# A change to a kernel

A Trainium2 kernel in Tile. Each change is traced through the code before it is run; then its result is given, and at the end why.

## The inputs

From the reference program:

~~~python
D_MODEL = 1024
BATCH = 1
SEQ = 128
DEPTH = 2
DEC_BATCH = 1
DEC_SEQ = 512
PAST_LEN = 128
GRID_W = 64
N_EVEN = (DEPTH + 1) // 2
N_ODD = DEPTH // 2
D_FF = 2816
N_MOD = 9
A_HEADS = 4
A_DK = 128
A_DV = 128
A_W = A_HEADS * A_DK
B_HEADS = 4
B_DK = 64
B_DV = 128
B_QK = B_HEADS * B_DK
B_V = B_HEADS * B_DV
GATE_RANK = 16
GLA_TAU = 16.0
CHUNK = 64
AB_SPLIT = (A_W, A_W, A_W, A_W, A_W, B_QK, B_QK, B_V, B_V, GATE_RANK, GATE_RANK)
AB_IN = sum(AB_SPLIT)
AB_OUT = A_W + B_V
C_HEADS = 16
C_KV_HEADS = 4
C_GROUPS = C_HEADS // C_KV_HEADS
C_HEAD_DIM = 64
C_Q = C_HEADS * C_HEAD_DIM
C_KV = C_KV_HEADS * C_HEAD_DIM
C_SPLIT = (C_Q, C_KV, C_KV)
C_IN = C_Q + 2 * C_KV
WINDOW = 128
BLOCK = 128
ROPE_AXIS_DIM = C_HEAD_DIM // 2
ROPE_FREQS = ROPE_AXIS_DIM // 2
ROPE_BASE = 10000.0
ALPHA = (2.0 * DEPTH) ** 0.25
BETA = (8.0 * DEPTH) ** -0.25
LN_EPS = 1e-5
RMS_EPS = 1e-6
NEG_BIG = -1e30
kernel_name = "hybrid_hgrn2_gla_swa_prefix_dit_step"
~~~

The reference program's inputs, by name, type and shape:

~~~text
x_prompt: float32 [1, 128, 1024]
x_sample: float32 [1, 512, 1024]
state_hgrn: float32 [1, 1, 2, 4, 128, 128]
state_gla: float32 [1, 1, 2, 4, 64, 128]
cache_k: float32 [1, 1, 128, 4, 64]
cache_v: float32 [1, 1, 128, 4, 64]
c: float32 [1, 1024]
c_ctx: float32 [1024]
w_mod: float32 [2, 1024, 9216]
b_mod: float32 [2, 9216]
ln_g: float32 [2, 3, 1024]
ln_b: float32 [2, 3, 1024]
ffn_w1: float32 [2, 2, 1024, 2816]
ffn_w3: float32 [2, 2, 1024, 2816]
ffn_w2: float32 [2, 2, 2816, 1024]
w_in_ab: float32 [1, 1024, 4128]
hgrn_lb: float32 [2, 2, 512]
gla_gate_up: float32 [1, 2, 16, 256]
gla_gate_b: float32 [1, 2, 256]
norm_a: float32 [1, 128]
norm_b: float32 [1, 128]
w_out_ab: float32 [1, 1024, 1024]
w_qkv_c: float32 [1, 1024, 1536]
sink_c: float32 [1, 16]
w_out_c: float32 [1, 1024, 1024]
~~~

## The kernel

This version passes the check below. Parts that the changes do not touch are left out, as marked.

~~~python
import math
from contextlib import ExitStack, nullcontext
import numpy as np
import concourse.bass as bass
import concourse.tile as tile
from concourse import mybir
from concourse._compat import with_exitstack
F32 = mybir.dt.float32
F32R = mybir.dt.float32r
BF16 = mybir.dt.bfloat16
U8 = mybir.dt.uint8
AF = mybir.ActivationFunctionType
ALU = mybir.AluOpType
AX = mybir.AxisListType
P = 128
D = 1024
KT = D // P
NTT = 5
NTOK = NTT * P
FF = 2816
FT = FF // P
ALPHA = 4.0 ** 0.25
LN_EPS = 1e-5
RMS_EPS = 1e-6
DOWN = {1: (0, 1), 3: (2,), 4: (3, 4), 6: (5, 6), 8: (7, 8), 10: (9, 10)}
DOWN_DIRECT = {4: (0, 1, 2, 3), 9: (4, 5, 6, 7, 8), 10: (9, 10)}
PLAIN = 2
HALF = NTOK // 2
NCH = NTOK // 64
@with_exitstack
def tile_backbone(ctx, tc, A):
    nc = tc.nc
    PS = bass.MemoryType.PSUM
    const = ctx.enter_context(tc.tile_pool(name="const", bufs=1))
    xp = ctx.enter_context(tc.tile_pool(name="xp", bufs=1))
    hp = ctx.enter_context(tc.tile_pool(name="hp", bufs=1))
    gp = ctx.enter_context(tc.tile_pool(name="gp", bufs=1))
    lnp = ctx.enter_context(tc.tile_pool(name="lnp", bufs=2))
    rawp = ctx.enter_context(tc.tile_pool(name="rawp", bufs=2))
    wp = ctx.enter_context(tc.tile_pool(name="wp", bufs=4))
    sm = ctx.enter_context(tc.tile_pool(name="sm", bufs=4))
    pst = ctx.enter_context(tc.tile_pool(name="pst", bufs=2, space=PS))
    def cload(name, shape, src, dt=F32):
        t = const.tile(shape, dt, name=name)
        nc.gpsimd.dma_start(t, src)
        return t
    self32 = lnp.tile([4, 2, P], F32, tag="hf", name="self32")
    nc.sync.dma_start(self32, A["sel"])
    ident = cload("ident", [P, P], A["ident"])
    x = [xp.tile([P, D], F32, name=f"x{t}") for t in range(NTT)]
    sel = const.tile([4, 2, P], F32R, name="sel")
    nc.scalar.copy(sel, self32)
    mhalf = const.tile([P, 8], F32, name="mhalf")
# ... lines 54 to 56 left out
    modc = [const.tile([P, 2, 72], F32, name=f"modc{l}") for l in range(2)]
    state = {}
    def after_pow(on=True):
        return tc.issue_after(state["pow"]) if on and "pow" in state else nullcontext()
    def pow_mhalf(dst, src, n):
        state["pow"] = nc.gpsimd.tensor_tensor(dst, src, mhalf[:, 0:n], op=ALU.pow).ins
    def split(raw, dst):
        nc.scalar.copy(dst[:, 0], raw)
        nc.vector.tensor_tensor(dst[:, 1], raw, dst[:, 0].bitcast(F32), op=ALU.subtract)
    def wunit(src, pool=None):
        raw = rawp.tile([P, D], F32, tag="raw", name="raw")
        nc.sync.dma_start(raw, src)
        w = (pool or wp).tile([P, 2, D], F32R, tag="w", name="w")
        split(raw, w)
        return w
    def mm3(out, lhi, llo, rhi, rlo, start, stop, **kw):
        nc.tensor.matmul(out, lhi, rhi, start=start, stop=False, **kw)
        nc.tensor.matmul(out, lhi, rlo, start=False, stop=False, **kw)
        nc.tensor.matmul(out, llo, rhi, start=False, stop=stop, **kw)
    hcur = {}
    def new_h():
        hcur["h"] = hp.tile([P, 2, KT, NTOK], F32R, tag="h", name="h")
    def mod_dot(l, ch, raw, cb, mp, vs=(0, 1)):
        for v in vs:
            j = mp.tile([P, D], BF16, tag="junk", name="junk")
            nc.vector.scalar_tensor_tensor(j, raw, 1.0, cb[v], op0=ALU.mult, op1=ALU.mult,
                                           accum_out=modc[l][:, v, ch:ch + 1])
    def mod_chunk(l, ch, cb, mp):
        raw = lnp.tile([P, D], F32, tag="hf", name="mraw")
        with after_pow():
            nc.sync.dma_start(raw, A["wmod"][l, ch])
        mod_dot(l, ch, raw, cb, mp)
    def mod_part_done(l, part):
        sl = slice(part * 8, part * 8 + 8)
        for v in range(2):
            nc.vector.tensor_tensor(modc[l][:, v, sl], modc[l][:, v, sl], bmod[:, l, sl], op=ALU.add)
    def gate_tile(l, part, half, pool=None):
        g = gp.tile([P, 2, D], F32, tag="gate", name="gate")
        gs = sm.tile([P, 8, 2, 2], F32R, tag="gs", name="gs", bufs=1)
# ... lines 96 to 99 left out
        for q in range(2):
            if pool is None:
                row = lnp.tile([4, 512], F32R, tag="hf", name="grow")
            else:
                row = pool.tile([4, 512], F32R, tag="junk", name="grow")
            pt = pst.tile([4, 512], F32, tag="t", name="gpt")
# ... lines 106 to 109 left out
            for v in range(2):
                ps = pst.tile([P, 512], F32, tag="t", name="gps")
# ... lines 112 to 114 left out
    abc = [const.tile([P, 2, 2, KT], F32, name=f"abc{i}") for i in range(2)]
    def affine_cols(i, l, part_shift, part_scale, ln):
        ab = abc[i]
        for v in range(2):
            s = modc[l][:, v, part_scale * 8:part_scale * 8 + 8]
            sh = modc[l][:, v, part_shift * 8:part_shift * 8 + 8]
            gcol, bcol = lncol[:, 0, ln], lncol[:, 1, ln]
            nc.vector.scalar_tensor_tensor(ab[:, v, 0], s, 1.0, gcol, op0=ALU.add, op1=ALU.mult)
            nc.vector.scalar_tensor_tensor(ab[:, v, 1], s, 1.0, bcol, op0=ALU.add, op1=ALU.mult)
            nc.vector.tensor_tensor(ab[:, v, 1], ab[:, v, 1], sh, op=ALU.add)
        return ab
    def to_hidden(t, src, ab, quarters=(0, 1)):
        v = 1 if t == 4 else 0
        h = hcur["h"]
        sl = slice(t * P, (t + 1) * P)
        hf = lnp.tile([P, KT, P], F32, tag="hf", name="hf")
        for q in quarters:
            ps = pst.tile([P, 4, P], F32, tag="t", name="trps")
# ... lines 133 to 146 left out
    def ln_rows(ln, pool, tag, bufs):
        rows = []
        for i in range(2):
            t = pool.tile([P, D], F32, tag=tag, name="lnbc", bufs=bufs)
            nc.gpsimd.dma_start(t, A["lnrow"][ln, i].unsqueeze(0).to_broadcast([P, D]))
            rows.append(t)
        return rows
    stats = {}
    def half_stats(t, dh):
        if t not in stats:
            stats[t] = sm.tile([P, 2, 6], F32, tag=f"bst{t}", name=f"bst{t}", bufs=1)
        nc.vector.bn_stats(stats[t][:, dh], x[t][:, dh * 512:(dh + 1) * 512])
    def layer_norm(t, ab, rows=None, out=None, hidden=True):
        xt = x[t]
        mv = sm.tile([P, 2], F32, tag="mv", name="mv")
        ve = sm.tile([P, 1], F32, tag="ve", name="ve")
# ... lines 163 to 165 left out
        else:
            nm = sm.tile([P, 1], F32, tag="nmr", name="nmr")
            j = rows[2].tile([P, D], BF16, tag="junk", name="junk")
# ... lines 169 to 171 left out
            j = rows[2].tile([P, D], BF16, tag="junk", name="junk")
            nc.scalar.activation(j, xt, AF.Square, bias=nm, accum_out=mv[:, 1:2])
            nc.vector.tensor_scalar(ve, mv[:, 1:2], 1.0 / D, LN_EPS, op0=ALU.mult, op1=ALU.add)
        rs = sm.tile([P, 1], F32, tag="rs", name="rs")
        pow_mhalf(rs, ve, 1)
        if out is None:
            nm = sm.tile([P, 1], F32, tag="nmr", name="nmr")
# ... lines 179 to 197 left out
    def ln_affine(ln):
        rows = {}
        def one(i, t):
            if i not in rows:
                rows[i] = lnp.tile([P, D], F32, tag="hf", name="lnbc")
                nc.sync.dma_start(rows[i], A["lnrow"][ln, i].unsqueeze(0).to_broadcast([P, D]))
            for h in range(2):
                sl = slice(h * 512, h * 512 + 512)
                nc.vector.tensor_tensor(x[t][:, sl], x[t][:, sl], rows[i][:, sl], op=(ALU.mult, ALU.add)[i])
        return [lambda i=i, t=t: one(i, t) for i in range(2) for t in range(NTT)]
    def fold(t, dh, ps, gate, first, last, eng=None):
        sl = slice(dh * 512, dh * 512 + 512)
        v = 1 if t == 4 else 0
        tmp = sm.tile([P, 512], F32, tag="ftmp", name="ftmp", bufs=2)
        state["dve"] = nc.vector.tensor_tensor(tmp, ps, gate[:, v, sl], op=ALU.mult).ins
        if first:
            nc.vector.scalar_tensor_tensor(x[t][:, sl], x[t][:, sl], ALPHA, tmp, op0=ALU.mult, op1=ALU.add)
        else:
            (eng or nc.vector).tensor_tensor(x[t][:, sl], x[t][:, sl], tmp, op=ALU.add)
        if last:
            half_stats(t, dh)
    def start(cp, gq, psu, raws, product):
        early = {(0, 4): 0, (1, 1): 1, (1, 2): 2}
        crow = lnp.tile([4, D], F32, tag="hf", name="crow")
        nc.sync.dma_start(crow, A["crow"])
        cc = sm.tile([P, KT, 2], F32, tag="cc", name="cc", bufs=1)
        nc.scalar.dma_start(cc, A["ccol"])
        flat = [wp.tile([P, 2, D], F32R, tag="w", name="wst").rearrange("p a b -> p (a b)") for _ in range(4)]
        flat += [gq.tile([P, 2 * 2 * NTOK], F32R, tag="g", name="gst")[:, :2 * D] for _ in range(4)]
# ... lines 227 to 241 left out
        for v in range(2):
            t = cp.tile([P, D], F32, tag="cb", name="cb", bufs=2)
            for q in range(2):
                ps = psu.tile([P, 512], F32, tag="u", name="cbps")
# ... lines 246 to 251 left out
        for q in range(2):
            ps = psu.tile([P, 512], F32, tag="u", name="mps")
# ... lines 254 to 259 left out
            row = lnp.tile([2, 512], F32, tag="hf", name="mrow")
            nc.scalar.copy(row, ps[0:2])
            pt = pst.tile([P, 4, 2], F32, tag="t", name="mpt")
# ... lines 263 to 276 left out
    lbr = const.tile([P, 2, 2, 4], F32, name="lbr")
    nc.gpsimd.dma_start(lbr, A["hgrn_lb"])
    lb = const.tile([P, 2, 2, 4], F32, name="lb")
    mx = sm.tile([P, 2, 4], F32, tag="lbm", name="lbm")
# ... lines 281 to 288 left out
    def ffn_direct(li, gate_spec, fillers, nxt, ln):
        with ExitStack() as c2:
            rawp2 = c2.enter_context(tc.tile_pool(name="rawp2", bufs=2))
            gq = c2.enter_context(tc.tile_pool(name="gq", bufs=6))
            et = c2.enter_context(tc.tile_pool(name="et", bufs=2))
            cp = c2.enter_context(tc.tile_pool(name="cp", bufs=1))
            psu = c2.enter_context(tc.tile_pool(name="psu", bufs=6, space=PS))
            cb = []
            for v in range(2 if li > 0 else 0):
                t = cp.tile([P, D], F32, tag="cb", name="cb", bufs=2)
# ... lines 299 to 304 left out
            def rawtile(src):
                count["raw"] += 1
                t = (rawp if count["raw"] % 4 in (1, 2) else rawp2).tile([P, D], F32, tag="raw", name="raw")
                nc.sync.dma_start(t, src)
                return t
            def first_raws(j):
                for i in range(2):
                    first[i, j] = rawtile(A["w13"][li, 0, i, j])
            def wsplit(raw, home=None):
                if home is None:
                    w = wp.tile([P, 2, D], F32R, tag="w", name="w")
                else:
                    w = home.tile([P, 2, 2, NTOK], F32R, tag="g", name="gw").rearrange("p a b c -> p (a b c)")
                    w = w[:, :2 * D].rearrange("p (a b) -> p a b", a=2)
                split(raw, w)
                return w
            NP = FT // 2
# ... lines 322 to 325 left out
            def step(n):
                at["n"] += n
                with tc.issue_after(state["dve"]):
                    while todo and (ntodo - len(todo)) * (3 * NP - 4 - late) < ntodo * at["n"]:
                        todo.pop(0)(cb, cp)
            def up(p, gt):
                ws, banks = {}, {}
                h = hcur["h"]
                def unit(i, j):
                    if (i, j) not in ws:
                        ws[i, j] = wsplit(first[i, j] if (p, li) == (0, 0) else rawtile(A["w13"][li, p, i, j]))
                    return ws[i, j]
                def part(g, i, j):
                    w = unit(i, j)
                    for m in range(2):
                        if j == 0:
                            banks[g, i, m] = psu.tile([P, 512], F32, tag="u", name="aps")
                        for k in range(4):
                            o = m * 512 + k * P
                            r = h[:, :, 4 * j + k, g * HALF:(g + 1) * HALF]
                            mm3(banks[g, i, m][:, :HALF], w[:, 0, o:o + P], w[:, 1, o:o + P], r[:, 0], r[:, 1],
                                j + k == 0, j == 1 and k == 3)
# ... lines 348 to 366 left out
                for n, (g, i) in enumerate(order):
                    for j in range(1 if n < early else 0, 2):
                        part(g, i, j)
                    v = et.tile([P, HALF], F32, tag="s", name="s")
# ... lines 371 to 378 left out
            def mms(bank, w, g, t, start, stop):
                for i in range(2):
                    o = i * 512
                    mm3(bank, g[:, 0, i, t * P:(t + 1) * P], g[:, 1, i, t * P:(t + 1) * P],
                        w[:, 0, o:o + 512], w[:, 1, o:o + 512], start and i == 0, stop and i == 1)
            def down(pairs, gs):
                n = len(pairs)
                for dh in range(2):
                    banks = [psu.tile([P, 512], F32, tag="u", name="bps") for _ in range(NTT)]
# ... lines 388 to 396 left out
            def down_last(pairs, gs):
# ... lines 398 to 404 left out
                for t in range(NTT):
                    for dh in range(2):
                        bank = psu.tile([P, 512], F32, tag="u", name="bps")
# ... lines 408 to 414 left out
            def product(n):
                if n == 0:
                    gts[0] = gq.tile([P, 2, 2, NTOK], F32R, tag="g", name="g")
                    ups[0] = up(0, gts[0])
                next(ups[0])
            if li == 0:
                cb = start(cp, gq, psu, first_raws, product)
            for p in range(NP):
                if p not in gts:
                    gts[p] = gq.tile([P, 2, 2, NTOK], F32R, tag="g", name="g")
# ... lines 425 to 435 left out
    def ffn_last(li, gate_spec, ln, outs):
        with ExitStack() as c2:
            rawp2 = c2.enter_context(tc.tile_pool(name="rawp2", bufs=2))
            tq = c2.enter_context(tc.tile_pool(name="tq", bufs=1))
            gq = c2.enter_context(tc.tile_pool(name="gq", bufs=2))
            et = c2.enter_context(tc.tile_pool(name="et", bufs=1))
            cp = c2.enter_context(tc.tile_pool(name="cp", bufs=1))
            psu = c2.enter_context(tc.tile_pool(name="psu", bufs=6, space=PS))
            count = {"raw": 0}
            def rawtile(src):
                count["raw"] += 1
                t = (rawp if count["raw"] % 4 in (1, 2) else rawp2).tile([P, D], F32, tag="raw", name="raw")
                nc.sync.dma_start(t, src)
                return t
            h = hcur["h"]
            tt = tq.tile([P, 6 * 4 * HALF], F32R, tag="t", name="tt").rearrange("p (j a k n) -> p j a k n", j=3, a=2, k=4)
            R = {"B11": h[:, :, 0:4, 0:HALF], "B21": h[:, :, 4:8, 0:HALF], "B22": h[:, :, 4:8, HALF:],
                 "T1": h[:, :, 0:4, HALF:], "T2": tt[:, 0], "T3": tt[:, 1], "T4": tt[:, 2]}
            def wsplit(raw):
                w = wp.tile([P, 2, D], F32R, tag="w", name="w")
                split(raw, w)
                return w
            def temp(tag="m"):
                return et.tile([P, HALF], F32, tag=tag, name=tag, bufs=4 if tag == "m" else 2)
# ... lines 460 to 463 left out
                    def terms(eng, a, *rest):
                        dst = temp()
                        for op, b in rest:
                            ins = eng.tensor_tensor(dst, a, b, op=op).ins
                            a = dst
                        return dst, ins
                    def fin(name, raw, eng):
                        hi = R[name][:, 0, k]
                        nc.scalar.copy(hi, raw)
                        eng.tensor_tensor(R[name][:, 1, k], raw, hi.bitcast(F32), op=sub)
# ... lines 474 to 482 left out
            def gsplit(gt, v, fi, j):
                sl = slice(j * HALF, (j + 1) * HALF)
                hi = gt[:, 0, fi, sl]
                nc.scalar.copy(hi, v)
                state["dve"] = nc.vector.tensor_tensor(gt[:, 1, fi, sl], v, hi.bitcast(F32), op=ALU.subtract).ins
            def plain(p, gt, extra):
# ... lines 489 to 493 left out
                def part(g, i, j):
                    w = ws[i, j]
                    for m in range(2):
                        if j == 0:
                            banks[g, i, m] = psu.tile([P, 512], F32, tag="u", name="aps")
                        for k in range(4):
                            o = m * 512 + k * P
                            r = h[:, :, 4 * j + k, g * HALF:(g + 1) * HALF]
                            mm3(banks[g, i, m][:, :HALF], w[:, 0, o:o + P], w[:, 1, o:o + P], r[:, 0], r[:, 1],
                                j + k == 0, j == 1 and k == 3)
# ... lines 504 to 514 left out
            def pair(p, gt, lead):
# ... lines 516 to 518 left out
                X, Y, Z = {}, {}, {}
                def comb(dst, a, b, op):
                    (nc.vector if lead else nc.gpsimd).tensor_tensor(dst, a, b, op=op)
                def prods(banks, w, name, start):
                    for m in range(2):
                        if start:
                            banks[m] = psu.tile([P, 512], F32, tag="u", name="aps")
                        r = R[name]
                        for k in range(4):
                            o = m * 512 + k * P
                            mm3(banks[m][:, :HALF], w[:, 0, o:o + P], w[:, 1, o:o + P], r[:, 0, k], r[:, 1, k],
                                start and k == 0, k == 3, skip_group_check=True)
                def add(dst, a, b, op=ALU.add):
                    nc.vector.tensor_tensor(dst, a, b, op=op)
                def hidden(a, b, i, j):
                    add(a, a, b, ALU.mult)
                    gsplit(gt, a, i, j)
                def m1_done():
                    for m in range(2):
                        nc.scalar.copy(m1[m], X[m][:, :HALF])
                def m5_done():
                    for m in range(2):
                        add(wv[m], m1[m], Z[m][:, :HALF])
                def c11():
                    v = temp("s")
                    nc.scalar.activation(v, X[0][:, :HALF], AF.Silu)
                    hidden(v, X[1][:, :HALF], 0, 0)
                def m6_done():
                    for m in range(2):
                        add(u2[m], Y[m][:, :HALF], m1[m])
                def summed(v, banks, i, j):
                    for m in range(2):
                        add(v[m], v[m], banks[m][:, :HALF])
                        if m == 0:
                            nc.scalar.activation(v[0], v[0], AF.Silu)
                    hidden(v[0], v[1], i, j)
# ... lines 555 to 591 left out
            NP = FT // 2
            def down(pairs, gs):
# ... lines 594 to 600 left out
                def part(t, dh, s):
                    if s == 0:
                        banks[t, dh] = psu.tile([P, 512], F32, tag="u", name="bps")
                    w, g = us[dh][s], gs[s]
                    for i in range(2):
                        o = i * 512
                        mm3(banks[t, dh], g[:, 0, i, t * P:(t + 1) * P], g[:, 1, i, t * P:(t + 1) * P],
                            w[:, 0, o:o + 512], w[:, 1, o:o + 512], s + i == 0, s == n - 1 and i == 1)
# ... lines 609 to 624 left out
            for p in range(NP):
                gts[p] = gt = gq.tile([P, 2, 2, NTOK], F32R, tag="g", name="g")
# ... lines 627 to 638 left out
    def mods(l, parts):
        fl = []
        for p in parts:
            for ch in range(8):
                def f(cb, cp, l=l, p=p, ch=ch):
                    mod_chunk(l, p * 8 + ch, cb, cp)
                    if ch == 7:
                        mod_part_done(l, p)
                fl.append(f)
        return fl
    def out_proj(src, blocks, gate, first, psp, tag, last=False, ab=None, home=None, ready=()):
        us = {kt: wunit(src[kt]) for kt in ready}
        order = [(t, dh) for t in range(NTT) for dh in range(2)]
        nopen = 2 if ready else 0
        banks = {}
        def part(t, dh, kts, ots, start, stop):
            if start:
                banks[t, dh] = psp.tile([P, 512], F32, tag=tag, name="ops")
            sl = slice(t * P, (t + 1) * P)
            for i, kt in enumerate(kts):
                hi, lo = ots[kt]
                mm3(banks[t, dh], hi[:, sl], lo[:, sl], us[kt][:, 0, dh * 512:dh * 512 + 512],
                    us[kt][:, 1, dh * 512:dh * 512 + 512], start and i == 0, stop and i == len(kts) - 1)
# ... lines 662 to 668 left out
        for kt in ots:
# ... lines 670 to 676 left out
    def proj_fm(w, psp, tag, evac, groups=(0, 1)):
        h = hcur["h"]
        for g in groups:
            sl = slice(g * HALF, (g + 1) * HALF)
            ps = psp.tile([P, 512], F32, tag=tag, name="pps")
            for k in range(KT):
                mm3(ps[:, :HALF], w[:, 0, k * P:(k + 1) * P], w[:, 1, k * P:(k + 1) * P],
                    h[:, 0, k, sl], h[:, 1, k, sl], k == 0, k == KT - 1)
            evac(ps[:, :HALF], g * HALF, HALF)
    def proj_tm(ws, psp, tag, evac, tiles=range(NTT)):
        h = hcur["h"]
        for t in tiles:
            ps = psp.tile([P, 512], F32, tag=tag, name="pps")
            for k in range(KT):
                w = ws[k // 4]
                o = (k % 4) * 256
                mm3(ps[:, :256], h[:, 0, k, t * P:(t + 1) * P], h[:, 1, k, t * P:(t + 1) * P],
                    w[:, 0, o:o + 256], w[:, 1, o:o + 256], k == 0, k == KT - 1)
            evac(ps[:, :256], t)
    def mixer_ab(nxt, ln):
        with ExitStack() as c2:
            c1 = c2.enter_context(tc.tile_pool(name="mc1", bufs=1))
            tp = c2.enter_context(tc.tile_pool(name="mtp", bufs=1))
            vsp = c2.enter_context(tc.tile_pool(name="vsp", bufs=1))
            c3 = c2.enter_context(ExitStack())
            ep = c3.enter_context(tc.tile_pool(name="mep", bufs=1))
            psp = c2.enter_context(tc.tile_pool(name="psp", bufs=2, space=PS))
            psc = c2.enter_context(tc.tile_pool(name="psc", bufs=2, space=PS))
            pso = c2.enter_context(tc.tile_pool(name="pso", bufs=2, space=PS))
            masks, ats = [], []
            rsm = c1.tile([P, NTOK + 64], BF16, name="rsm")
            nrm = c1.tile([P, 2], F32, name="nrm")
            gub = c1.tile([P, 2, 2], F32, name="gub")
            def setup():
                with after_pow():
                    setup_tiles()
            def setup_tiles():
                nc.gpsimd.memset(rsm, 1.0)
                nc.gpsimd.memset(rsm.rearrange("p (c t) -> p c t", t=64)[:, :, 0:1], 0.0)
                for d in range(2):
                    m = c1.tile([P, 512], U8, name=f"mk{d}")
                    mf = lnp.tile([P, 512], F32, tag="hf", name="mf")
# ... lines 719 to 721 left out
                for d in range(2):
                    a = c1.tile([P, 512], F32, name=f"ats{d}")
# ... lines 724 to 727 left out
            def scan_unit(q, k, la, d, scale):
                if d == 0:
                    nc.vector.tensor_tensor_scan(la, rsm[:, 0:NTOK], la, 0.0, op0=ALU.mult, op1=ALU.add)
                    last = 63
                else:
                    nc.vector.tensor_tensor_scan(la[:, ::-1], rsm[:, 1:NTOK + 1][:, ::-1], la[:, ::-1], 0.0,
                                                 op0=ALU.mult, op1=ALU.add)
                    last = 0
                bv = la.rearrange("p (c t) -> p c t", t=64)
                qd = tp.tile([P, NTOK], F32, tag="qd", name="qd", bufs=4)
                nc.scalar.activation(qd, la, AF.Exp, scale=scale)
                nc.vector.tensor_tensor(qd, qd, q, op=ALU.mult)
                ki = ep.tile([P, NTOK], F32, tag="ki", name="ki", bufs=2)
                nc.scalar.activation(ki, la, AF.Exp, scale=-scale)
                nc.vector.tensor_tensor(ki, ki, k, op=ALU.mult)
                eb = tp.tile([P, NCH], F32, tag="eb", name="eb", bufs=4)
                nc.scalar.activation(eb, bv[:, :, last], AF.Exp, scale=scale)
                ku = ep.tile([P, NTOK], F32, tag="ku", name="ku", bufs=1)
                nc.vector.tensor_tensor(ku.rearrange("p (c t) -> p c t", t=64),
                                        bv[:, :, last:last + 1].to_broadcast([P, NCH, 64]), bv, op=ALU.subtract)
                nc.scalar.activation(ku, ku, AF.Exp, scale=scale)
                nc.vector.tensor_tensor(ku, ku, k, op=ALU.mult)
                kt = ep.tile([P, NTT, P], F32, tag="kt", name="kt", bufs=3)
                for q4, n in ((0, 4), (4, 1)):
                    ps = pst.tile([P, 4, P], F32, tag="t", name="kps")
                    for i in range(n):
                        t = q4 + i
                        nc.tensor.transpose(ps[:, i], ku[:, t * P:(t + 1) * P], ident)
                    nc.scalar.copy(kt[:, q4:q4 + n], ps[:, :n])
                return qd, ki, kt, eb
            def intra(units, r0, rn, v, h, t0, n):
                for d in range(2):
                    qd, ki = units[d][0], units[d][1]
                    ps = psc.tile([P, 4, P], F32, tag="c", name="atps")
                    for i in range(n):
                        sl = slice((t0 + i) * P, (t0 + i + 1) * P)
                        nc.tensor.matmul(ps[:, i], ki[r0:r0 + rn, sl], qd[r0:r0 + rn, sl], start=i == 0,
                                         stop=i == n - 1, skip_group_check=True)
                    nc.vector.copy_predicated(ats[d][:, :n * P], masks[d][:, :n * P],
                                              ps[:, :n].rearrange("p a b -> p (a b)"))
                att = tp.tile([P, 4, P], F32, tag="att", name="att", bufs=2)
                nc.vector.tensor_tensor(att[:, :n].rearrange("p a b -> p (a b)"),
                                        ats[0][:, :n * P], ats[1][:, :n * P], op=ALU.add)
                o = pso.tile([P, 4, P], F32, tag="o", name="o")
                for i in range(n):
                    nc.tensor.matmul(o[:, i], att[:, i], v[:, t0 + i, h * P:(h + 1) * P], start=i == 0, stop=False,
                                     skip_group_check=True)
                return o
            def chain(order, d, S, heads, unit, done):
                _, _, kt, eb = unit
                upd_chunks = order if done is not None else order[:-1]
                upd, states = {}, {}
                for par in range(2):
                    cs = [c for c in upd_chunks if c % 2 == par]
                    ps = psc.tile([P, 4, P], F32, tag="c", name="ups")
                    rows = slice(par * 64, par * 64 + 64)
                    for i, c in enumerate(cs):
                        for (r0, rn, h, v) in heads:
                            nc.tensor.matmul(ps[r0:r0 + rn, i], kt[rows, c // 2, r0:r0 + rn],
                                             v[rows, c // 2, h * P:(h + 1) * P],
                                             start=i == 0, stop=i == len(cs) - 1, skip_group_check=True)
                        upd[c] = ps[:, i]
                for c in order:
                    states[c] = S
                    if c in upd:
                        Sn = tp.tile([P, P], F32, tag="S", name="Sn", bufs=11)
                        if S is None:
                            nc.vector.tensor_copy(Sn, upd[c])
                        else:
                            nc.vector.scalar_tensor_tensor(Sn, S, eb[:, c:c + 1], upd[c], op0=ALU.mult, op1=ALU.add)
                        S = Sn
                if done is not None:
                    done(d, S)
                return states
            def inter(order, states, heads, unit, outs, t0):
                for c in order[::-1]:
                    if states[c] is None:
                        continue
                    for (r0, rn, h, v), o in zip(heads, outs):
                        p0 = (c % 2) * 64
                        nc.tensor.matmul(o[p0:p0 + 64, c // 2 - t0], unit[0][r0:r0 + rn, c * 64:c * 64 + 64],
                                         states[c][r0:r0 + rn], start=False, stop=False, skip_group_check=True)
            def finish(o, t0, n, h, sg, w, hi, lo):
                sq = tp.tile([P, 4, P], F32, tag="att", name="sq", bufs=2)
                nc.scalar.activation(sq[:, :n], o[:, :n], AF.Square)
                ss = sm.tile([P, 4], F32, tag="ss", name="ss")
                nc.vector.tensor_reduce(ss[:, :n], sq[:, :n], op=ALU.add, axis=AX.X)
                nc.vector.tensor_scalar(ss[:, :n], ss[:, :n], 1.0 / P, RMS_EPS, op0=ALU.mult, op1=ALU.add)
                rs = sm.tile([P, 4], F32, tag="rs4", name="rs4")
                pow_mhalf(rs[:, :n], ss[:, :n], n)
                on = tp.tile([P, 4, P], F32, tag="att", name="on", bufs=2)
                nc.vector.tensor_tensor(on[:, :n], o[:, :n], rs[:, :n].unsqueeze(2).to_broadcast([P, n, P]),
                                        op=ALU.mult)
                nc.vector.tensor_tensor(on[:, :n], on[:, :n], sg[:, t0:t0 + n, h * P:(h + 1) * P], op=ALU.mult)
                tps = pst.tile([P, 4, P], F32, tag="t", name="otps")
                for i in range(n):
                    nc.tensor.transpose(tps[:, i], on[:, i], ident)
                sl = slice(t0 * P, (t0 + n) * P)
                src = tps[:, :n].rearrange("p a b -> p (a b)")
                nc.scalar.activation(hi[:, sl], src, AF.Copy, scale=w)
                nc.vector.scalar_tensor_tensor(lo[:, sl], src, w, hi[:, sl].bitcast(F32), op0=ALU.mult,
                                               op1=ALU.subtract)
# ... lines 830 to 833 left out
            ots = {}
            un = {}
            opened = {}
            st0 = {}
            keep = {}
            def silu(dst, ps):
                nc.scalar.activation(dst, ps, AF.Abs)
                nc.scalar.activation(dst, dst, AF.Exp, scale=-1.0)
                nc.scalar.activation(dst, dst, AF.Ln, bias=1.0)
                nc.vector.scalar_tensor_tensor(dst, ps, 0.0, dst, op0=ALU.min, op1=ALU.subtract)
                nc.scalar.activation(dst, dst, AF.Exp)
                return nc.vector.tensor_tensor(dst, dst, ps, op=ALU.mult).ins
            def V(pi):
                v = vsl[pi] = vsp.tile([P, NTT, 256], F32, tag="vv", name="v", bufs=3)
                ws = [wunit(A["win_tm"][pi * 4 + i]) for i in range(2)]
                def value_evac(ps, t):
                    if pi >= 2:
                        nc.scalar.copy(v[:, t], ps)
                        return
                    with tc.issue_after(silu(v[:, t], ps)):
                        if pi == 1:
                            aff[5 + t]()
                proj_tm(ws, psp, "p", value_evac)
            def SG(pi):
                sg = sgl[pi] = vsp.tile([P, NTT, 256], F32, tag="vv", name="sg", bufs=3)
                ws = [wunit(A["win_tm"][pi * 4 + 2 + i]) for i in range(2)]
                def gate_evac(ps, t):
                    with tc.issue_after(silu(sg[:, t], ps)):
                        if pi == 0:
                            aff[t]()
                proj_tm(ws, psp, "p", gate_evac)
            def PA(h):
                s0 = tp.tile([P, 2, P], F32, tag="s0", name="s0", bufs=2)
# ... lines 867 to 869 left out
                for d in range(2):
                    w = wunit(A["win_fm"][h * 3 + d])
                    f = tp.tile([P, NTOK], F32, tag="f", name="f", bufs=2)
                    mn = ep.tile([P, NTOK], F32, tag="ku" if d == 0 else "q", name="mn", bufs=1)
                    def ev(ps, o, n, f=f, mn=mn):
                        nc.scalar.activation(f[:, o:o + n], ps, AF.Abs)
                        nc.vector.tensor_scalar(mn[:, o:o + n], ps, 0.0, None, op0=ALU.min)
# ... lines 877 to 887 left out
                for d in range(2):
# ... lines 889 to 895 left out
                    k = tp.tile([P, NTOK], F32, tag="k", name="k", bufs=2)
# ... lines 897 to 900 left out
                q = ep.tile([P, NTOK], F32, tag="q", name="q", bufs=1)
# ... lines 902 to 905 left out
            def PB(pj):
                s0 = tp.tile([P, 2, P], F32, tag="s0", name="s0", bufs=2)
# ... lines 908 to 911 left out
                gup = ep.tile([P, 2, P], F32, tag="gup", name="gup", bufs=1)
                nc.gpsimd.dma_start(gup, A["gate_up"][:, :, pj * P:(pj + 1) * P].rearrange("s p n -> p s n"))
                if pj == 0:
                    w = wunit(A["win_fm"][16])
                    keep["bz"] = lnp.tile([P, NTOK], F32, tag="hf", name="bz")
                    proj_fm(w, psp, "p", lambda ps, o, n: nc.scalar.copy(keep["bz"][:, o:o + n], ps))
                las, mns = [], []
                for d in range(2):
                    la = tp.tile([P, NTOK], F32, tag="f", name="la", bufs=2)
                    mn = ep.tile([P, NTOK], F32, tag="ku" if d == 0 else "q", name="mn", bufs=1)
                    for g in range(2):
                        sl = slice(g * HALF, (g + 1) * HALF)
                        ps = psp.tile([P, 512], F32, tag="p", name="lps")
                        nc.tensor.matmul(ps[:, :HALF], gup[:, d], keep["bz"][:, sl], start=True, stop=True)
                        nc.scalar.activation(la[:, sl], ps[:, :HALF], AF.Abs, bias=gub[:, d, pj:pj + 1])
                        nc.vector.tensor_scalar(mn[:, sl], ps[:, :HALF], gub[:, d, pj:pj + 1], 0.0,
# ... lines 928 to 937 left out
                k = tp.tile([P, NTOK], F32, tag="k", name="k", bufs=2)
                proj_fm(w, psp, "p", lambda ps, o, n: nc.scalar.copy(k[:, o:o + n], ps))
                w = wunit(A["win_fm"][12 + pj * 2])
                q = ep.tile([P, NTOK], F32, tag="q", name="q", bufs=1)
                proj_fm(w, psp, "p", lambda ps, o, n: nc.scalar.activation(q[:, o:o + n], ps, AF.Copy, scale=0.125))
                un[4 + pj] = [scan_unit(q, k, las[d], d, 1.0 / 16.0) for d in range(2)]
            def heads_of(u):
                if u < 4:
                    return [(0, P, u % 2, vsl[u // 2])]
                return [(0, 64, 0, vsl[u - 2]), (64, 64, 1, vsl[u - 2])]
            def saver(u):
                def save(d, S):
                    if u < 4:
                        nc.gpsimd.dma_start(A["new_hgrn"][d, u], S)
                    else:
                        o = 2 * (u - 4)
                        nc.gpsimd.dma_start(A["new_gla"][d, o:o + 2].rearrange("h p e -> (h p) e"), S)
                return save
            def C(u, sample):
                t0, n, order = (0, 4, samp) if sample else (4, 1, prom)
                heads = heads_of(u)
                outs = [intra(un[u], r0, rn, v, h, t0, n) for (r0, rn, h, v) in heads]
                states = [chain(order[d], d, st0[u][:, d] if sample else None, heads, un[u][d],
                                None if sample else saver(u)) for d in range(2)]
                for d in range(2):
                    inter(order[d], states[d], heads, un[u][d], outs, t0)
                opened[u, sample] = outs
            def F(u, sample):
                pi = u // 2 if u < 4 else u - 2
                t0, n = (0, 4) if sample else (4, 1)
                if pi not in ots:
                    ots[pi] = {}
                    tags = ("f", "k", "f", "k") if pi == 3 else ("ot",) * 4
                    for h in range(2):
                        ots[pi][2 * pi + h] = [tp.tile([P, NTOK], F32R, tag=tags[2 * h + i], name="ot",
                                                       bufs=2 if pi == 3 else 4) for i in range(2)]
                for (r0, rn, h, v), o in zip(heads_of(u), opened.pop((u, sample))):
                    finish(o, t0, n, h, sgl[pi], nrm[:, pi // 2:pi // 2 + 1], *ots[pi][2 * pi + h])
            def DD(pi):
                for _ in out_proj(A["wout_ab"], lambda: ots[pi], keep["gate"], pi == 0, psp, "p"):
                    pass
            def CF(u, sample):
                C(u, sample)
                F(u, sample)
            PA(0)
            keep["gate"] = gate_tile(0, 5, False)
            V(0)
            SG(0)
            C(0, True)
            F(0, True)
            CF(0, False)
            PA(1)
            C(1, True)
            V(1)
            F(1, True)
            CF(1, False)
            PA(2)
            DD(0)
            C(2, True)
            SG(1)
            F(2, True)
            CF(2, False)
            PA(3)
            C(3, True)
# ... lines 1002 to 1020 left out
            keep["home"] = c3.enter_context(tc.tile_pool(name="wlast", bufs=2))
            for _ in last:
                pass
    def mixer_c(nxt, ln):
        with ExitStack() as c2:
            c1 = c2.enter_context(tc.tile_pool(name="cc1", bufs=1))
            tp = c2.enter_context(tc.tile_pool(name="ctp", bufs=1))
            psu = c2.enter_context(tc.tile_pool(name="psu", bufs=6, space=PS))
            tab = c1.tile([P, 2, 4, 64], F32, name="tab")
            nc.gpsimd.dma_start(tab, A["rope"])
            mkl = tp.tile([P, 2, P], F32, tag="qst", name="mkl", bufs=1)
            nc.gpsimd.dma_start(mkl, A["mask_c"])
            mk = c1.tile([P, 2, P], BF16, name="mk")
            nc.vector.tensor_copy(mk, mkl)
            idb = c1.tile([P, P], BF16, name="idb")
            nc.vector.tensor_copy(idb, ident)
            idr = c1.tile([P, P], F32R, name="idr")
            nc.vector.tensor_copy(idr, ident)
            snk = c1.tile([P, 2, 16], F32, name="snk")
            nc.gpsimd.dma_start(snk[:, 0], A["sink"].unsqueeze(0).to_broadcast([P, 16]))
            nc.vector.tensor_scalar(snk[:, 1], snk[:, 0], -1.0, None, op0=ALU.mult)
            kS = c1.tile([P, 4, 2, 6, P], F32R, name="kS")
            vt = c1.tile([P, 6, 256], F32, name="vt")
            POS = {0: 0, 1: 1, 2: 2, "c": 3, 3: 4, "p": 5}
            def rope(dst, ps, t):
                cos = tab[:, 0, t:t + 1].to_broadcast([P, 4, 64])
                nc.vector.tensor_tensor(dst, ps, cos, op=ALU.mult)
                tmp = tp.tile([P, 4, 64], F32, tag="rt", name="rt", bufs=2)
                s5 = ps.rearrange("p h (a z f) -> p h a z f", a=2, z=2)
                d5 = tmp.rearrange("p h (a z f) -> p h a z f", a=2, z=2)
                sn = tab[:, 1, t].rearrange("p (a z f) -> p a z f", a=2, z=2)
                for z in range(2):
                    nc.vector.tensor_tensor(d5[:, :, :, z], s5[:, :, :, 1 - z],
                                            sn[:, :, z].unsqueeze(1).to_broadcast([P, 4, 2, 16]), op=ALU.mult)
                nc.vector.tensor_tensor(dst, dst, tmp, op=ALU.add)
            def keys(kr, pos):
                ks = tp.tile([P, 4, 2, P], F32R, tag="pr", name="kst", bufs=2)
                nc.scalar.copy(ks[:, :, 0, 0:64], kr)
                nc.scalar.copy(ks[:, :, 1, 64:128], kr)
                nc.vector.tensor_tensor(ks[:, :, 0, 64:128], kr, ks[:, :, 0, 0:64].bitcast(F32), op=ALU.subtract)
                nc.scalar.copy(ks[:, :, 1, 0:64], ks[:, :, 0, 64:128].bitcast(F32))
                for q in range(2):
                    ps = pst.tile([P, 4, P], F32R, tag="t", name="ktp")
                    for i in range(4):
                        nc.tensor.transpose(ps[:, i], ks[:, q * 2 + i // 2, i % 2], idr)
                    nc.scalar.copy(kS[:, q * 2:q * 2 + 2, :, pos],
                                   ps.rearrange("p (a b) e -> p a b e", a=2))
            kc = tp.tile([P, 4, 64], F32, tag="kr", name="kc", bufs=2)
# ... lines 1069 to 1072 left out
            def k_evac(ps, t):
                kr = tp.tile([P, 4, 64], F32, tag="kr", name="kr", bufs=2)
                pv = ps.rearrange("p (h e) -> p h e", h=4)
                aff[t]()
                if t < 4:
                    rope(kr, pv, t)
                    keys(kr, POS[t])
                else:
                    nc.scalar.copy(kr, pv)
                    nc.gpsimd.dma_start(A["new_k"], kr)
                    keys(kr, POS["p"])
            def v_evac(ps, t):
                nc.scalar.copy(vt[:, t], ps)
                aff[5 + t]()
                if t == 4:
                    nc.gpsimd.dma_start(A["new_v"].rearrange("p h e -> p (h e)"), vt[:, 4])
# ... lines 1089 to 1095 left out
            def stage_a(u):
# ... lines 1097 to 1100 left out
                ps = psu.tile([P, 512], F32, tag="u", name="qps")
# ... lines 1102 to 1107 left out
                qr = tp.tile([P, 4, 64], F32, tag="qr", name="qr", bufs=1)
# ... lines 1109 to 1112 left out
                qs = tp.tile([P, 4, P], F32R, tag="qst", name="qst", bufs=1)
# ... lines 1114 to 1116 left out
            def stage_a2(u):
                qs = qsts.pop(u)
                tps = pst.tile([P, 4, P], F32R, tag="t", name="qtp")
                for i in range(4):
                    nc.tensor.transpose(tps[:, i], qs[:, i], idr)
                qSs[u] = tp.tile([P, 4, P], F32R, tag="qS", name="qS", bufs=3)
                nc.scalar.copy(qSs[u], tps)
            def stage_b(u, e):
                j, t = divmod(u, NTT)
                blks = blocks[t]
                W = len(blks) * P
# ... lines 1128 to 1134 left out
                pr = tp.tile([P, 2, 512], F32, tag="pr", name="pr", bufs=2)
                prs[u, e] = pr
                mx = sm.tile([P, 2], F32, tag="mx", name="mx")
                banks = []
                for i in range(2):
                    ps = psu.tile([P, 512], F32, tag="u", name="sps")
# ... lines 1141 to 1156 left out
                nm = sm.tile([P, 2], F32, tag="nm", name="nm")
                nc.vector.scalar_tensor_tensor(nm, mx, -0.125, nsk, op0=ALU.mult, op1=ALU.min)
                es = sm.tile([P, 2], F32, tag="es", name="es")
                nc.vector.tensor_tensor(es, psk, nm, op=ALU.add)
                nc.scalar.activation(es, es, AF.Exp)
                rsum = sm.tile([P, 2], F32, tag="rsum", name="rsum")
# ... lines 1163 to 1169 left out
            def stage_c(u, e):
                nb = len(blocks[u % NTT])
                pr = prs.pop((u, e))
                pT = tp.tile([P, 4, 2, P], F32, tag="pT", name="pT", bufs=3)
                for i in range(2):
                    tps = psu.tile([P, 4, P], F32, tag="u", name="ptp")
                    for c in range(nb):
                        nc.tensor.transpose(tps[:, c], pr[:, i, c * P:(c + 1) * P], ident)
                    nc.scalar.copy(pT[:, :nb, i], tps[:, :nb])
                pTu[u, e] = pT
            def stage_c2(u):
# ... lines 1181 to 1184 left out
                po = psu.tile([P, 512], F32, tag="u", name="po")
# ... lines 1186 to 1191 left out
                ot = tp.tile([P, 2, 2, P], F32R, tag="ot", name="ot", bufs=2)
# ... lines 1193 to 1195 left out
            def stage_d(u):
# ... lines 1197 to 1203 left out
                for dh in range(2):
                    ps = psu.tile([P, 512], F32, tag="u", name="ops")
# ... lines 1206 to 1211 left out
            NU = 4 * NTT
# ... lines 1213 to 1233 left out
    outs = [A["y_sample"][t * P:(t + 1) * P, :] for t in range(4)] + [A["y_prompt"]]
# ... lines 1235 to 1240 left out
_OUTS = [("y_prompt", (128, 1024)), ("y_sample", (512, 1024)), ("new_hgrn", (2, 4, 128, 128)),
         ("new_gla", (2, 4, 64, 128)), ("new_k", (128, 4, 64)), ("new_v", (128, 4, 64))]
def _layout(i):
# ... lines 1244 to 1262 left out
    def fm(c0, n=P):
        u = np.zeros((D, P), np.float32)
        u[:, :n] = w[:, c0:c0 + n]
        return u.reshape(KT, P, P).transpose(1, 0, 2).reshape(P, D)
    def tm(m, c0):
        u = m[:, c0:c0 + 256].reshape(2, 4, P, 256).transpose(0, 2, 1, 3).reshape(2, P, D)
        return [u[0], u[1]]
# ... lines 1270 to 1305 left out
    a["mask_fb"] = f(np.stack([np.tile(same & (m <= l), (1, 4)), np.tile(same & (m >= l), (1, 4))]))
# ... lines 1307 to 1317 left out
def kernel(**inputs):
# ... lines 1319 to 1322 left out
    A = {}
    for name, arr in _layout({k: np.asarray(v) for k, v in inputs.items()}).items():
        arrays[f"in_{name}"] = arr
        A[name] = nc.dram_tensor(f"in_{name}", arr.shape, mybir.dt.from_np(arr.dtype), kind="ExternalInput").ap()
    for name, shape in _OUTS:
        A[name] = nc.dram_tensor(f"out_{name}", shape, F32, kind="ExternalOutput").ap()
# ... lines 1329 to 1336 left out
~~~

## The check

Each version is built for the chip and then run in the instruction-level simulator with its race detector on. The run must end, and the outputs must be finite and agree with the reference within bounds. A version can fail by a data race, a semaphore race, a deadlock, NaN or inf, wrong values, a read of memory that it has not written, or a refusal by the build. The simulator fills memory that was never written with NaN and refuses most reads of bytes that still belong to an earlier tile. Tile gives a tile its slot at its first write; tiles of one tag take their slots in the order in which the code first writes them, while other ready work may be reordered; a deadlock over slots is found when the kernel is built.

## Change 1, to the kernel above

~~~diff
--- before.py
+++ after.py
@@ -756,37 +756,48 @@
                     nc.scalar.copy(kt[:, q4:q4 + n], ps[:, :n])
                 return qd, ki, kt, eb
             def intra(units, r0, rn, v, h, t0, n):
-                for d in range(2):
+                banks = [psc.tile([P, 4, P], F32, tag="c", name="atps") for _ in range(2)]
+                ins = None
+                for d in (1, 0):
                     qd, ki = units[d][0], units[d][1]
-                    ps = psc.tile([P, 4, P], F32, tag="c", name="atps")
-                    for i in range(n):
-                        sl = slice((t0 + i) * P, (t0 + i + 1) * P)
-                        nc.tensor.matmul(ps[:, i], ki[r0:r0 + rn, sl], qd[r0:r0 + rn, sl], start=i == 0,
-                                         stop=i == n - 1, skip_group_check=True)
+                    with tc.issue_after(ins) if ins else nullcontext():
+                        for i in range(n):
+                            sl = slice((t0 + i) * P, (t0 + i + 1) * P)
+                            last = nc.tensor.matmul(banks[d][:, i], ki[r0:r0 + rn, sl], qd[r0:r0 + rn, sl],
+                                                    start=i == 0, stop=i == n - 1, skip_group_check=True).ins
+                    ins = last
+                for d in (1, 0):
                     nc.vector.copy_predicated(ats[d][:, :n * P], masks[d][:, :n * P],
-                                              ps[:, :n].rearrange("p a b -> p (a b)"))
+                                              banks[d][:, :n].rearrange("p a b -> p (a b)"))
                 att = tp.tile([P, 4, P], F32, tag="att", name="att", bufs=2)
                 nc.vector.tensor_tensor(att[:, :n].rearrange("p a b -> p (a b)"),
                                         ats[0][:, :n * P], ats[1][:, :n * P], op=ALU.add)
                 o = pso.tile([P, 4, P], F32, tag="o", name="o")
-                for i in range(n):
-                    nc.tensor.matmul(o[:, i], att[:, i], v[:, t0 + i, h * P:(h + 1) * P], start=i == 0, stop=False,
-                                     skip_group_check=True)
-                return o
+                def put():
+                    for i in range(n):
+                        nc.tensor.matmul(o[:, i], att[:, i], v[:, t0 + i, h * P:(h + 1) * P], start=i == 0,
+                                         stop=False, skip_group_check=True)
+                return o, put
             def chain(order, d, S, heads, unit, done):
                 _, _, kt, eb = unit
                 upd_chunks = order if done is not None else order[:-1]
                 upd, states = {}, {}
-                for par in range(2):
+                banks = [psc.tile([P, 4, P], F32, tag="c", name="ups") for _ in range(2)]
+                ins = None
+                for par in (1, 0):
                     cs = [c for c in upd_chunks if c % 2 == par]
-                    ps = psc.tile([P, 4, P], F32, tag="c", name="ups")
+                    ps = banks[par]
                     rows = slice(par * 64, par * 64 + 64)
-                    for i, c in enumerate(cs):
-                        for (r0, rn, h, v) in heads:
-                            nc.tensor.matmul(ps[r0:r0 + rn, i], kt[rows, c // 2, r0:r0 + rn],
-                                             v[rows, c // 2, h * P:(h + 1) * P],
-                                             start=i == 0, stop=i == len(cs) - 1, skip_group_check=True)
-                        upd[c] = ps[:, i]
+                    with tc.issue_after(ins) if ins else nullcontext():
+                        for i, c in enumerate(cs):
+                            for (r0, rn, h, v) in heads:
+                                last = nc.tensor.matmul(ps[r0:r0 + rn, i], kt[rows, c // 2, r0:r0 + rn],
+                                                        v[rows, c // 2, h * P:(h + 1) * P],
+                                                        start=i == 0, stop=i == len(cs) - 1,
+                                                        skip_group_check=True).ins
+                            upd[c] = ps[:, i]
+                    ins = last if cs else ins
+                state["ups"] = ins
                 for c in order:
                     states[c] = S
                     if c in upd:
@@ -959,8 +970,13 @@
                 outs = [intra(un[u], r0, rn, v, h, t0, n) for (r0, rn, h, v) in heads]
                 states = [chain(order[d], d, st0[u][:, d] if sample else None, heads, un[u][d],
                                 None if sample else saver(u)) for d in range(2)]
-                for d in range(2):
-                    inter(order[d], states[d], heads, un[u][d], outs, t0)
+                with tc.issue_after(state["ups"]):
+                    for _, put in outs:
+                        put()
+                outs = [o for o, _ in outs]
+                with tc.issue_after(state["ups"]):
+                    inter(order[0], states[0], heads, un[u][0], outs, t0)
+                inter(order[1], states[1], heads, un[u][1], outs, t0)
                 opened[u, sample] = outs
             def F(u, sample):
                 pi = u // 2 if u < 4 else u - 2
~~~

### Trace

1. Hunks in order.
 a. `intra`: two `psc` tiles (tag "c", bufs=2) are named up front. The score matmuls run for d=1 and then d=0, with `tc.issue_after(ins)` between them. The two `copy_predicated` calls follow in the order 1, 0. The value matmuls into `o` (`pso`, tag "o", bufs=2) move into a closure `put`, and the return value becomes `(o, put)`.
 b. `chain`: two "c" tiles are named up front, and the update matmuls run for par=1 and then par=0 with an issue edge. The last matmul is kept as `state["ups"]`.
 c. `C`: after both chains, the `put` closures run under `issue_after(state["ups"])`, then `inter` for d=0 under the same edge, then `inter` for d=1 without one.

2. Slots in `intra`. Could naming both banks before use swap or starve the two "c" slots? A slot is given at first write. The first writes in code order are `banks[1]` (d=1, i=0) and `banks[0]` (d=0, i=0), and the pool has two slots. For u=0 sample, n=4, each tile is 4*128*4 = 2048 bytes, one bank. The d=0 matmul waits for the last d=1 matmul, i=3, which needs only slot one. Both banks are then read by `copy_predicated`, so two slots suffice. With two heads (u=4), the second call's `banks[1]` needs a release from the first call's `copy_predicated`. That VectorE instruction needs only work already traced, so nothing turns back on itself.

3. Data in `intra`. Does the reversed order mix directions? `qd, ki = units[d][0], units[d][1]` is re-read per d and lands in `banks[d]`. The later loop pairs `ats[d]`, `masks[d]` and `banks[d][:, :n]`. For the prompt case, n=1 and t0=4, so one matmul carries start and stop both true, and the read covers `[:, :1]`, exactly what was written. The second head's predicated writes into `ats` follow the first head's add through a tracked write-after-read. Values match the old ones.

4. The closure. Could `put` see a later head's variables? `o`, `att`, `v`, `h`, `t0` and `n` are locals or parameters of a separate `intra` call, and the `i` inside `put` is its own. Each head keeps its own set.

5. Lifetime of `att`, tag "att", bufs=2. It is now held across both chains. u<4 holds one; u>=4 holds two, which is the full pool. Between `intra` and `put` only `chain` runs, and `chain` allocates tags "c" and "S" alone. `finish` takes `sq` and `on` from the same tag, but its calls are traced after `put`. Earlier `on` tiles are released by `nc.tensor.transpose(tps[:, i], on[:, i], ident)`, traced earlier and independent of this `C` call's new edges. Two slots are enough, with none spare.

6. `o`, tag "o", bufs=2. The first write moves later, into `put`. Two heads write o0 and o1, each one bank. Printed uses free them by `F` before the next `C` needs more than two: C(0,True), F(0,True), then CF(0,False). The middle of the schedule (1002 to 1020) is left out, but the number of `o` tiles per `C` call is unchanged.

7. `chain`, sample case, taking the four tiles as eight chunks, of which `order[:-1]` gives seven. Par 1 and par 0 receive four and three in some split; each list fits the four columns of the tile. The rows are `par * 64`, and `ps = banks[par]`, so kt rows 64 to 127 write `banks[1]` and rows 0 to 63 write `banks[0]`. The Trainium skill's PSUM page warns that different row tiles must not write one bank at the same time; the two parities are in distinct live tiles. On slot reuse, the intervening VectorE reads of `upd[c]` must finish first. `upd[c] = ps[:, i]` stays inside the c loop. Prompt: two chunks, 8 and 9, one per parity, so `last` is always bound and `state["ups"]` is never None.

8. Flags in `chain`. `start=i == 0` clears bits for the quadrants written. For u>=4 the heads write partitions 0-63 and 64-127, separate quadrants. Each later i writes a fresh column group and overwrites on clear bits. This is the same pattern as earlier, with only the parity order turned.

9. Does a cycle arise through the new edge? The `put` matmuls follow the last update matmul of chain d=1. That matmul needs both "c" slots, hence all chain d=0 reads by the Sn instructions. Chain d=0 writes 7 Sn tiles from 11 slots and needs no `put`.

10. The harder question is tag "S" with bufs=11. The two sample chains together write 14. Sn number 12, in chain d=1, needs an Sn of chain d=0 back, and those are read by `inter` for d=0. That `inter` now waits on `state["ups"]`. Does `state["ups"]` wait on Sn 12? The update matmuls of chain d=1 read only `kt` and `v` and write the "c" banks; both banks are filled before any d=1 Sn. So after Sn 7 the d=1 updates run, then `put`, then `inter` d=0, which frees Sn tiles for 12, 13 and 14. The scheduler can place this ready TensorE work while VectorE waits for a slot. `inter` for d=1 needs those later states and deliberately carries no issue edge. What closes this is that the edge around `order[0]` is `with tc.issue_after(state["ups"])`, with `ups` taken before the Sn loop.

11. Accumulation into `o`. `put` is traced before `inter`, both writing the same o columns, so the write dependency keeps `put` first. `put` i=0 has start true and clears the whole bank's bits; i=1 to 3 overwrite; `inter` uses start=False and adds. Had any `inter` preceded `put` i=0, its sum would be lost, but in trace order both directions come after every `put`. Middle trip: c=4 in `inter` adds to `o[0:64, 2]`, already written by i=2. For u>=4, head 0 always uses row tile 0 into o0 and head 1 row tile 64 into o1, distinct banks; `put` spans all 128 rows and so overlaps both row groups. TensorE matmuls start and complete in program order, as the skill's TensorE page states.

12. Consumers. `outs = [o for o, _ in outs]` precedes `inter` and `opened[u, sample] = outs`, so `F` unpacks plain tiles in `zip(heads_of(u), ...)`. `state` is the outer dict, and "ups" collides with neither "pow" nor "dve". `.ins` is used on other engine results in the same way, and the edges sit between TensorE instructions. `v` (tag "vv", bufs=3) is read a little later by `put`, but still inside the same `C` call. `ki` and `kt` are freed by the same readers as earlier. No new tile size or operand kind appears.

13. Weighing. No data, flag or slot fault emerged. The riskiest new access is the delayed `inter` d=0, which holds Sn slots while chain d=1 wants more than 11. It is closed because the update matmuls recorded in `state["ups"]` depend on no d=1 Sn. The full hold on `att` with two heads comes next, and `put` preceding `finish` closes it. The left-out middle of the mixer schedule is a small remainder. The forecast is that this version should pass.

Verdict before the run: it passes the check (chance of passing: 86 in 100).

### Result

The version passed the check. It also gave the right result on a Trainium2 chip.

## Why change 1 passed

A near version deadlocked:

~~~text
DeadlockException: Deadlock detected!
Tile s0_5799 (needed by I-5800, InstDMACopy from kernel.py::880) is waiting for a slot of tag 's0' (without tag= or offset=, a tile's tag is its name) of pool 'mtp' (bufs=2); all of that tag's slots are held by s0_4453, s0_5235.
Tile gup_7764 (needed by I-7765, InstDMACopy from kernel.py::926) is waiting for a slot of tag 'gup' (without tag= or offset=, a tile's tag is its name) of pool 'mep' (bufs=1); all of that tag's slots are held by gup_6995.
Tile atps_5192 (needed by I-5193, InstMatmult from kernel.py::766) is waiting for a slot of tag 'c' of pool 'psc' (bufs=2); all of that tag's slots are held by ups_5127, ups_5128.
[cut]
~~~

From that version to this one:

~~~diff
--- before.py
+++ after.py
@@ -817,8 +817,6 @@
                     for (r0, rn, h, v), o in zip(heads, outs):
                         p0 = (c % 2) * 64
-                        ins = nc.tensor.matmul(o[p0:p0 + 64, c // 2 - t0], unit[0][r0:r0 + rn, c * 64:c * 64 + 64],
-                                               states[c][r0:r0 + rn], start=False, stop=False,
-                                               skip_group_check=True).ins
-                return ins
+                        nc.tensor.matmul(o[p0:p0 + 64, c // 2 - t0], unit[0][r0:r0 + rn, c * 64:c * 64 + 64],
+                                         states[c][r0:r0 + rn], start=False, stop=False, skip_group_check=True)
             def finish(o, t0, n, h, sg, w, hi, lo):
                 sq = tp.tile([P, 4, P], F32, tag="att", name="sq", bufs=2)
@@ -977,7 +975,7 @@
                         put()
                 outs = [o for o, _ in outs]
-                ins = inter(order[1], states[1], heads, un[u][1], outs, t0)
-                with tc.issue_after(ins):
+                with tc.issue_after(state["ups"]):
                     inter(order[0], states[0], heads, un[u][0], outs, t0)
+                inter(order[1], states[1], heads, un[u][1], outs, t0)
                 opened[u, sample] = outs
             def F(u, sample):
~~~

The easiest place to break is tag "S": `Sn = tp.tile([P, P], F32, tag="S", name="Sn", bufs=11)`. A sample `C` covers four tiles, so eight chunks, and `order[:-1]` makes 7 `Sn` per direction, 14 against 11 slots. The last three of the second chain need slots given back by `inter` for direction 0.

The passing version holds that `inter` only behind `state["ups"]`, the last update matmul of the second chain. That matmul reads `kt` and `v` and needs no `Sn` of its own direction. It does need "c" slots, which the first chain's seven `Sn` release, and those fit in 11. So direction 0 can drain, and direction 1 then gets its slots.

The near version put direction 0 under `tc.issue_after(ins)`, with `ins` the last matmul of direction 1's `inter`. That last matmul itself reads the initial state `st0`, but `inter` runs `order[::-1]`, so it stands in queue order behind the matmuls that read all 7 second-chain states, some of which need direction 0's slots: a cycle.

The printed message fits. `atps_5192` waits on tag 'c', held by `ups_5127` and `ups_5128`, likely the second chain's banks whose `Sn` readers are stuck. The 's0' and 'gup' waits are likely downstream. The tag "S" wait is not in the printed part. The rule comes from the code's counts and Tile's slot waits.

The trace in hindsight. The forecast was right. Step 10 decided it: 14 `Sn`, 11 slots, and `state["ups"]` free of any second-chain `Sn`. The near version's deadlock supports that step.

One clause of step 10 is false: "both banks are filled before any d=1 Sn". The first d=1 `Sn` reads `st0`, `eb` and its own `upd[c]`, in one bank, so nothing makes it wait for the other parity's bank. The argument needs that the updates read no `Sn` and that their "c" slots are released by the first chain's seven `Sn`, which holds.

Steps 7 and 10 took chunk sets from `samp` and `prom`, whose definitions are left out. The pass settles the doubts over the full `att` pool (step 5) and the unprinted middle of the schedule (step 6) for the build. The separate chip run gave the right result.

To carry over. When an issue edge delays the readers that free a tag's slots, count the tiles against `bufs` and check that neither the instruction waited on nor anything it depends on or stands behind in queue order needs a tile that can only get its slot from those readers.
